# A change to a kernel

A Trainium2 kernel in Tile for eight cores. Each change is traced through the code before it is run; then its result is given, and at the end why.

## The inputs

From the reference program:

~~~python
D_MODEL = 1024
BATCH = 1
SEQ = 1024
DEPTH = 1
HEAD_DIM = 64
N_HEADS_A = 8
N_HEADS_B = 8
N_KV_B = 2
GQA_GROUP = N_HEADS_B // N_KV_B
D_A = N_HEADS_A * HEAD_DIM
D_B = N_HEADS_B * HEAD_DIM
D_KV_B = N_KV_B * HEAD_DIM
D_MIX = D_A + D_B
SPLITS = (D_A, 2 * D_A, 3 * D_A, 4 * D_A, 4 * D_A + D_B, 4 * D_A + D_B + D_KV_B, 4 * D_A + D_B + 2 * D_KV_B)
D_IN = 4 * D_A + 2 * D_B + 2 * D_KV_B
DIL_PATTERNS = ((128, 1), (512, 4), (2048, 16))
BLOCK = 128
GRID_W = 64
ROPE_THETA = 10000.0
N_BUCKETS = 32
MAX_DISTANCE = 1024
PLE_DIM = 256
EPS = 1e-6
NEG_INF = -1e30
kernel_name = "hybrid_dilated_gqa2drope_encoder_layer"
_drawn_inputs = setup_float32
def setup_float32(seed: int = 0) -> dict:
    key = jax.random.key(0)
    ks = jax.random.split(key, 13)
    f32 = jnp.float32
    x = jax.random.normal(ks[0], (BATCH, SEQ, D_MODEL), f32)
    p = jax.random.normal(ks[1], (DEPTH, BATCH, SEQ, PLE_DIM), f32)
    ln_g = 1.0 + 0.02 * jax.random.normal(ks[2], (DEPTH, D_MODEL), f32)
    w_in = jax.random.normal(ks[3], (DEPTH, D_MODEL, D_IN), f32) * D_MODEL ** -0.5
    qn_a = 1.0 + 0.02 * jax.random.normal(ks[4], (DEPTH, HEAD_DIM), f32)
    kn_a = 1.0 + 0.02 * jax.random.normal(ks[5], (DEPTH, HEAD_DIM), f32)
    qn_b = 1.0 + 0.02 * jax.random.normal(ks[6], (DEPTH, HEAD_DIM), f32)
    kn_b = 1.0 + 0.02 * jax.random.normal(ks[7], (DEPTH, HEAD_DIM), f32)
    w_out = jax.random.normal(ks[8], (DEPTH, D_MIX, D_MODEL), f32) * D_MIX ** -0.5
    w_ple = jax.random.normal(ks[9], (DEPTH, PLE_DIM, D_MODEL), f32) * PLE_DIM ** -0.5
    w_pgate = jax.random.normal(ks[10], (DEPTH, D_MODEL, D_MODEL), f32) * D_MODEL ** -0.5
    rel_bias = 0.5 * jax.random.normal(ks[11], (N_BUCKETS, N_HEADS_A), f32)
    return {"x": x, "p": p, "ln_g": ln_g, "w_in": w_in, "qn_a": qn_a, "kn_a": kn_a,
            "qn_b": qn_b, "kn_b": kn_b, "w_out": w_out, "w_ple": w_ple,
            "w_pgate": w_pgate, "rel_bias": rel_bias}
def setup_float32(seed=0):
    import zlib
    import numpy as np
    out = dict(_drawn_inputs(seed))
    spreads = {}
    factors = {'ln_g': 8.0,
     'qn_a': 8.0,
     'kn_a': 8.0,
     'qn_b': 8.0,
     'kn_b': 8.0,
     'rel_bias': 2.916,
     'p': 3.567,
     'w_ple': 3.582,
     'w_pgate': 5.101}
    for name, (base, spread) in spreads.items():
        noise = np.random.default_rng([zlib.crc32(name.encode()), seed]).standard_normal(out[name].shape)
        drawn = base * np.exp(spread * noise) if base else spread * noise
        out[name] = __import__('jax').numpy.asarray(drawn.astype(out[name].dtype))
    for name, factor in factors.items():
        out[name] = (out[name] * factor).astype(out[name].dtype)
    return out
def setup_inputs():
    return {k: jnp.asarray(v).astype(jnp.bfloat16) for k, v in setup_float32(0).items()}
~~~

## The kernel

This version passes the check below. Lines that stand in the diff are not repeated here, as marked.

~~~python
import math
import numpy as np
from concourse import mybir, bass
from concourse.kernels.custom_comms.mesh import tile_mesh_alltoall_device, tile_mesh_allgather_device
# ... lines 5 to 21 stand in the diff
    large = 8 + (np.log(nf / np.float32(8)) / np.float32(math.log(1024 / 8)) * np.float32(8)).astype(np.int32)
# ... lines 23 to 50 stand in the diff
    eye = np.eye(128, dtype=np.float32)
# ... lines 52 to 316 stand in the diff
~~~

## The check

Each version is built for the chip and then run in the instruction-level simulator with its race detector on. The run must end, and the outputs must be finite and agree with the reference within bounds. A version can fail by a data race, a semaphore race, a deadlock, NaN or inf, wrong values, a read of memory that it has not written, or a refusal by the build. The simulator fills memory that was never written with NaN and refuses most reads of bytes that still belong to an earlier tile. Tile gives a tile its slot at its first write; tiles of one tag take their slots in the order in which the code first writes them, while other ready work may be reordered; a deadlock over slots is found when the kernel is built.

## Change 1, to the kernel above

~~~diff
--- before.py
+++ after.py
@@ -5,17 +5,16 @@
 F = mybir.ActivationFunctionType
 A = mybir.AluOpType
 X = mybir.AxisListType
+ET = mybir.EngineType
 BF = mybir.dt.bfloat16
 FH = mybir.dt.float16
 F32 = mybir.dt.float32
 CORES = ("core_a", "core_b", "hbm")
 EPS = 1e-6
 MASK = -60000.0
+GROUPS = [list(range(8))]
 def input_shard_spec():
-    return {
-        "rel_bias": (None, CORES),
-        "p": (None, None, CORES, None),
-    }
+    return {"rel_bias": (None, CORES)}
 def _bucket(rel):
     n = np.abs(rel)
     nf = np.maximum(n, 8).astype(np.float32)
@@ -23,28 +22,29 @@
     large = np.minimum(large, 15)
     return np.where(rel > 0, 16, 0) + np.where(n < 8, n, large)
 def _bias_const():
-    d = np.arange(-1023, 1025)
-    c = (np.abs(d) <= 64).astype(int) + ((d % 4 == 0) & (np.abs(d) <= 256)) + ((d % 16 == 0) & (np.abs(d) <= 1023))
-    oh = np.zeros((33, 2048), np.float32)
-    oh[_bucket(d), np.arange(2048)] = 1.0
-    oh[32] = np.where(c > 0, np.log(np.maximum(c, 1)), MASK)
-    both = np.zeros((33, 2, 2048), np.float32)
-    both[:, 0] = oh
-    both[:, 1, :2047] = oh[:, :2047][:, ::-1]
-    return both.reshape(33, 4096).astype(np.float16)
+    o = np.zeros((33, 4, 512), np.float32)
+    i = np.arange(512) - 255
+    for s in range(4):
+        d = i if s < 2 else -i
+        if s % 2 == 0:
+            c = (np.abs(d) <= 64).astype(int)
+        else:
+            c = (np.abs(d) <= 64).astype(int) + (d % 4 == 0)
+            d = 4 * d
+        o[_bucket(d), s, np.arange(512)] = 1.0
+        o[32, s] = np.where(c > 0, np.log(np.maximum(c, 1)), MASK)
+    return o.reshape(33, 2048).astype(np.float16)
 def _rope_const():
     n = 16
     inv = (10000.0 ** (-np.arange(n, dtype=np.float32) / n)).astype(np.float32)
     t = np.arange(1024)
     ang = np.concatenate([(t // 64)[:, None] * inv, (t % 64)[:, None] * inv], -1).astype(np.float32)
-    cos, sin = np.cos(ang), np.sin(ang)
-    C = np.repeat(cos, 2, -1)
-    S = np.stack([-sin, sin], -1).reshape(1024, 64)
-    out = np.stack([C, S], 1)
-    return out.reshape(8, 128, 2, 64).transpose(1, 2, 0, 3).reshape(128, 1024).astype(np.float16)
+    out = np.stack([np.cos(ang), np.sin(ang)], 1)
+    return out.reshape(8, 128, 2, 32).transpose(1, 2, 0, 3).reshape(128, 512).astype(np.float16)
 def kernel(tc, ins, outs):
     nc = tc.nc
     pid = nc.sync.partition_id()
+    pidv = nc.vector.partition_id()
     x = ins["x"][0]
     w = ins["w_in"][0]
     V, S, G, T = nc.vector, nc.scalar, nc.gpsimd, nc.tensor
@@ -52,265 +52,410 @@
     ident_c = nc.inline_tensor(np.concatenate([eye, eye[::-1]], 1).astype(np.float16), name="ident_c")
     rope_c = nc.inline_tensor(_rope_const(), name="rope_c")
     bias_c = nc.inline_tensor(_bias_const(), name="bias_c")
-    bvec_d = nc.dram_tensor("bvec_d", [2, 2048], FH)
+    bvec_d = nc.dram_tensor("bvec_d", [4, 512], FH)
+    v_d = nc.dram_tensor("v_d", [1024, 65], FH)
     with tc.sbuf_pool(name="cst", bufs=1) as cst, tc.sbuf_pool(name="wk", bufs=2) as wk, \
-            tc.psum_pool(name="pA", bufs=3) as pA, tc.psum_pool(name="pS", bufs=2) as pS:
+            tc.psum_pool(name="pA", bufs=3) as pA, tc.psum_pool(name="pS", bufs=2) as pS, \
+            tc.manual_schedule(engines={ET.PE, ET.Activation, ET.DVE, ET.SP}):
+        def big():
+            return pA.tile([128, 1024], F32, name="a")
         idj = cst.tile([128, 256], FH, name="idj")
-        nc.sync.dma_start(out=idj[:], in_=ident_c[:])
         ident, anti = idj[:, 0:128], idj[:, 128:256]
-        identb = cst.tile([128, 128], BF, name="identb")
-        V.tensor_copy(identb[:], ident)
         gl = cst.tile([8, 128], BF, name="gl")
-        nc.scalar.dma_start(out=gl[:], in_=ins["ln_g"][0].rearrange("(k p) -> k p", p=128))
-        xs = [None] * 8
+        xT = cst.tile([128, 2, 8, 512], BF, name="xT")
         wraw = cst.tile([128, 8, 8, 64], BF, name="wraw")
         wv = w.rearrange("(k p) n -> p k n", p=128)
         pidq = pid // 4
-        def load_x(i):
-            xs[i] = cst.tile([128, 1024], BF, name=f"x{i}")
-            nc.sync.dma_start(out=xs[i][:], in_=x[i * 128:(i + 1) * 128, :])
+        wsrc = [pid * 64, pid * 64 + 2048, pid * 64 + 512, pidq * 64 + 2560,
+                pid * 64 + 1024, pid * 64 + 1536, pidq * 64 + 2688, pid * 64 + 2816]
         def load_w(c):
-            for k in (2 * c, 2 * c + 1):
-                nc.sync.dma_start(out=wraw[:, k, 0:4, :],
-                                  in_=wv[:, k, 0:2048].rearrange("p (j c) -> p j c", j=4)[:, :, bass.ds(pid * 64, 64)])
-                nc.sync.dma_start(out=wraw[:, k, 5:7, :],
-                                  in_=wv[:, k, 2560:2816].rearrange("p (j c) -> p j c", j=2)[:, :, bass.ds(pidq * 64, 64)])
-            nc.sync.dma_start(out=wraw[:, 2 * c:2 * c + 2, 4, :], in_=wv[:, 2 * c:2 * c + 2, bass.ds(pid * 64 + 2048, 64)])
-            nc.sync.dma_start(out=wraw[:, 2 * c:2 * c + 2, 7, :], in_=wv[:, 2 * c:2 * c + 2, bass.ds(pid * 64 + 2816, 64)])
-        load_x(0)
-        for c in range(4):
+            ks = slice(4 * c, 4 * c + 4)
+            for j, off in enumerate(wsrc):
+                nc.sync.dma_start(out=wraw[:, ks, j, :], in_=wv[:, ks, bass.ds(off, 64)])
+        def load_x(h, k):
+            nc.sync.dma_start_transpose(out=xT[:, h, k, :], in_=x[h * 512:(h + 1) * 512, k * 128:(k + 1) * 128])
+        nc.sync.dma_start(out=gl[:], in_=ins["ln_g"][0].rearrange("(k p) -> k p", p=128))
+        nc.sync.dma_start(out=idj[:], in_=ident_c[:])
+        for c in range(2):
+            for k in range(4 * c, 4 * c + 4):
+                load_x(0, k)
             load_w(c)
-            load_x(c + 1)
-        for i in range(5, 8):
-            load_x(i)
-        bias_s = cst.tile([33, 4096], FH, name="bias_s")
-        nc.scalar.dma_start(out=bias_s[:], in_=bias_c[:])
-        rb = cst.tile([33, 1], FH, name="rb")
+        for k in range(8):
+            load_x(1, k)
+        rope = cst.tile([128, 2, 8, 32], FH, name="rope")
+        G.dma_start(out=rope[:].rearrange("p a b c -> p (a b c)"), in_=rope_c[:])
+        gbc = cst.tile([128, 2, 64], BF, name="gbc")
+        G.dma_start(out=gbc[:, 0, :], in_=ins["qn_b"][0:1, :].broadcast_to([128, 64]))
+        G.dma_start(out=gbc[:, 1, :], in_=ins["kn_b"][0:1, :].broadcast_to([128, 64]))
+        ga2 = cst.tile([64, 2], BF, name="ga2")
+        G.dma_start(out=ga2[:, 0:1], in_=ins["qn_a"][0:1, :].rearrange("a d -> d a"))
+        G.dma_start(out=ga2[:, 1:2], in_=ins["kn_a"][0:1, :].rearrange("a d -> d a"))
         rbb = cst.tile([32, 1], BF, name="rbb")
-        nc.scalar.dma_start(out=rbb[:], in_=ins["rel_bias"][:, :])
-        G.memset(rb[:], 1.0)
-        V.tensor_copy(rb[0:32, :], rbb[:])
-        rope = cst.tile([128, 2, 8, 64], FH, name="rope")
-        nc.scalar.dma_start(out=rope[:].rearrange("p a b c -> p (a b c)"), in_=rope_c[:])
-        gbc = cst.tile([128, 2, 64], BF, name="gbc")
-        nc.scalar.dma_start(out=gbc[:, 0, :], in_=ins["qn_b"][0:1, :].broadcast_to([128, 64]))
-        nc.scalar.dma_start(out=gbc[:, 1, :], in_=ins["kn_b"][0:1, :].broadcast_to([128, 64]))
-        ga2 = cst.tile([64, 2], BF, name="ga2")
-        nc.scalar.dma_start(out=ga2[:, 0:1], in_=ins["qn_a"][0:1, :].rearrange("a d -> d a"))
-        nc.scalar.dma_start(out=ga2[:, 1:2], in_=ins["kn_a"][0:1, :].rearrange("a d -> d a"))
-        gA = cst.tile([64, 1], F32, name="gA")
-        V.scalar_tensor_tensor(gA[:], ga2[:, 0:1], 0.125, ga2[:, 1:2], A.mult, A.mult)
+        G.dma_start(out=rbb[:], in_=ins["rel_bias"][:, :])
+        bias_s = cst.tile([33, 2048], FH, name="bias_s")
+        G.dma_start(out=bias_s[:], in_=bias_c[:])
+        wz = cst.tile([128, 512], BF, name="wz")
+        V.memset(wz[:], 0.0)
+        warm = big()
+        for i in range(10):
+            T.matmul(warm[:, 0:512], wz[:, 0:128], wz[:], start=True, stop=True)
+        identb = cst.tile([128, 128], BF, name="identb")
+        V.tensor_copy(identb[:], ident)
         lg = cst.tile([128, 8], F32, name="lg")
         lgp = pS.tile([128, 8], BF, name="s")
         T.transpose(lgp[:], gl[:], identb[0:8, 0:8])
         V.tensor_copy(lg[:], lgp[:])
-        wt = cst.tile([128, 8, 512], FH, name="wt")
-        for k in range(8):
-            (V if k % 2 else G).tensor_scalar(wt[:, k, :], wraw[:, k].rearrange("p a b -> p (a b)"), lg[:, k:k + 1], None, A.mult)
         gsc = cst.tile([128, 2, 64], F32, name="gsc")
         G.tensor_scalar(gsc[:, 0, :], gbc[:, 0, :], 0.125, None, A.mult)
         G.tensor_copy(gsc[:, 1, :], gbc[:, 1, :])
         gsw = cst.tile([128, 2, 64], F32, name="gsw")
         gv = gsc[:].rearrange("p a (b c) -> p (a b) c", c=2)
         gw = gsw[:].rearrange("p a (b c) -> p (a b) c", c=2)
-        G.tensor_copy(gw[:, :, 0:1], gv[:, :, 1:2])
+        G.tensor_scalar(gw[:, :, 0:1], gv[:, :, 1:2], -1.0, None, A.mult)
         G.tensor_copy(gw[:, :, 1:2], gv[:, :, 0:1])
         RC = cst.tile([128, 8, 2, 64], FH, name="RC")
         RS = cst.tile([128, 8, 2, 64], FH, name="RS")
         for j in range(2):
-            G.tensor_tensor(RC[:, :, j, :], rope[:, 0], gsc[:, j:j + 1, :].broadcast_to([128, 8, 64]), A.mult)
-            G.tensor_tensor(RS[:, :, j, :], rope[:, 1], gsw[:, j:j + 1, :].broadcast_to([128, 8, 64]), A.mult)
-        brow = cst.tile([1, 4096], FH, name="brow")
-        for j in range(4):
-            bp = pA.tile([128, 1024], F32, name="a")
-            for h in range(2):
-                T.matmul(bp[0:1, h * 512:(h + 1) * 512], rb[:], bias_s[:, j * 1024 + h * 512:j * 1024 + (h + 1) * 512], start=True, stop=True)
-            S.copy(brow[:, j * 1024:(j + 1) * 1024], bp[0:1, :])
-        nc.scalar.dma_start(out=bvec_d[:].rearrange("a b -> (a b)").unsqueeze(0), in_=brow[:])
-        strips = []
-        for a in range(2):
-            st = cst.tile([128, 1920], FH, name=f"strip{a}")
-            src = bvec_d[a:a + 1, 0:1920]
-            src = bass.AP(src.tensor, src.offset, [[1, 128], [1, 1920]])
-            nc.scalar.dma_start(out=st[:], in_=src)
-            strips.append(st)
+            for c in range(2):
+                for dst, tb, gg in ((RC, 0, gsc), (RS, 1, gsw)):
+                    d = dst[:, :, j, :].rearrange("p t (d c) -> p t d c", c=2)[:, :, :, c]
+                    g1 = gg[:, j:j + 1, :].rearrange("p o (d c) -> p o d c", c=2)[:, :, :, c]
+                    G.tensor_tensor(d, rope[:, tb], g1.broadcast_to([128, 8, 32]), A.mult)
         qA = cst.tile([128, 1024], FH, name="qA")
         kA = cst.tile([128, 1024], FH, name="kA")
         qB = cst.tile([128, 1024], FH, name="qB")
         kB = cst.tile([128, 1024], FH, name="kB")
+        vg = cst.tile([128, 8, 2, 130], FH, name="vg")
         for t in (qA, kA):
             G.memset(t[64:128, :], 0.0)
         for t in (qB, kB):
             G.memset(t[0:64, :], 0.0)
         G.memset(kA[64:65, :], 1.0)
         G.memset(kB[0:1, :], 1.0)
-        vg = cst.tile([128, 8, 2, 130], FH, name="vg")
-        G.memset(vg[:], 1.0)
-        nh = cst.tile([128, 8], F32, name="nh")
-        G.memset(nh[:], -0.5)
-        ssx = cst.tile([128, 8], F32, name="ssx")
+        G.memset(vg[:, :, :, 64:65], 1.0)
+        wt = cst.tile([128, 8, 512], FH, name="wt")
+        sqx = cst.tile([128, 8, 512], BF, name="sqx")
+        ones = cst.tile([128, 1], BF, name="ones")
+        V.memset(ones[:], 1.0)
         msx = cst.tile([128, 8], F32, name="msx")
-        rx = cst.tile([128, 8], F32, name="rx")
         epx = cst.tile([128, 8], F32, name="epx")
-        rq = cst.tile([128, 8, 4], F32, name="rq")
+        rt = cst.tile([128, 4, 10], F32, name="rt")
         ssq = cst.tile([128, 8, 4], F32, name="ssq")
-        xT = cst.tile([128, 8, 8, 128], BF, name="xT")
-        qk = cst.tile([128, 8, 2, 2, 64], FH, name="qk")
-        for t in range(4):
-            pj = pA.tile([128, 2, 512], F32, name="a")
+        qk = cst.tile([128, 8, 4, 64], FH, name="qk")
+        pj = [None] * 4
+        def proj(t, k):
             for u in range(2):
                 i = 2 * t + u
-                junk = wk.tile([128, 1024], FH, name="junk")
-                S.activation(junk[:], xs[i][:], F.Square, accum_out=ssx[:, i:i + 1])
-                xp = pS.tile([128, 8, 128], BF, name="s")
+                T.matmul(pj[t][:, u * 512:(u + 1) * 512], xT[:, i // 4, k, (i % 4) * 128:(i % 4) * 128 + 128], wt[:, k, :],
+                         start=(k == 0), stop=(k == 7))
+        def rowstat(h):
+            mp = pS.tile([128, 4], F32, name="s")
+            for i in range(4):
                 for k in range(8):
-                    T.transpose(xp[:, k, :], xs[i][:, k * 128:(k + 1) * 128], identb[:])
-                V.tensor_copy(xT[:, i], xp[:])
-                for k in range(8):
-                    T.matmul(pj[:, u, :], xT[:, i, k, :], wt[:, k, :], start=(k == 0), stop=(k == 7))
+                    T.matmul(mp[:, i:i + 1], sqx[:, k, i * 128:(i + 1) * 128], ones[:], start=(k == 0), stop=(k == 7))
+            hs = slice(4 * h, 4 * h + 4)
+            V.tensor_scalar(msx[:, hs], mp[:], 1.0 / 1024, EPS, A.mult, A.add)
+            V.tensor_scalar(epx[:, hs], msx[:, hs], EPS, None, A.mult)
+        def s1(t):
+            sq = wk.tile([128, 2, 256], F32, name="sq")
+            S.activation(sq[:], pj[t][:].rearrange("p (u c) -> p u c", u=2)[:, :, 0:256], F.Square)
+            return sq
+        def s2(t, sq):
             sl = slice(2 * t, 2 * t + 2)
-            G.tensor_scalar(msx[:, sl], ssx[:, sl], 1.0 / 1024, EPS, A.mult, A.add)
-            G.tensor_tensor(rx[:, sl], msx[:, sl], nh[:, 0:2], A.pow)
-            G.tensor_scalar(epx[:, sl], msx[:, sl], EPS, None, A.mult)
-            pv = pj[:].rearrange("p u (b c) -> p u b c", b=2)
-            sq = wk.tile([128, 2, 2, 128], F32, name="sq")
-            for u in range(2):
-                S.activation(sq[:, u], pv[:, u, :, 0:128], F.Square)
-            V.tensor_reduce(ssq[:, sl, :], sq[:].rearrange("p u b (j d) -> p u (b j) d", d=64), X.X, A.add)
+            V.tensor_reduce(ssq[:, sl, :], sq[:].rearrange("p u (h d) -> p u h d", d=64), X.X, A.add)
+            V.scalar_tensor_tensor(rt[:, t, 0:8].rearrange("p (u h) -> p u h", u=2), ssq[:, sl, :], 1.0 / 64,
+                                   epx[:, sl].unsqueeze(2).broadcast_to([128, 2, 4]), A.mult, A.add)
+            V.tensor_copy(rt[:, t, 8:10], msx[:, sl])
+            S.activation(rt[:, t, :], rt[:, t, :], F.Sqrt)
+            V.reciprocal(rt[:, t, :], rt[:, t, :])
+        def s3(t):
+            sl = slice(2 * t, 2 * t + 2)
+            V.tensor_tensor(qk[:, sl].rearrange("p u h d -> p u (h d)").rearrange("p u (h d) -> p u h d", d=64),
+                            pj[t][:].rearrange("p (u c) -> p u c", u=2)[:, :, 0:256].rearrange("p u (h d) -> p u h d", d=64),
+                            rt[:, t, 0:8].rearrange("p (u h) -> p u h", u=2).unsqueeze(3).broadcast_to([128, 2, 4, 64]), A.mult)
             for u in range(2):
                 i = 2 * t + u
-                G.tensor_scalar(rq[:, i, :], ssq[:, i, :], 1.0 / 64, epx[:, i:i + 1], A.mult, A.add)
-            G.tensor_tensor(rq[:, sl, :], rq[:, sl, :], nh[:].rearrange('p (a b) -> p a b', a=2), A.pow)
+                S.activation(vg[:, i].rearrange("p b (j d) -> p (b j) d", d=65)[:, :, 0:64],
+                             pj[t][:, u * 512 + 256:(u + 1) * 512].rearrange("p (b d) -> p b d", d=64), F.Copy,
+                             scale=rt[:, t, 8 + u:9 + u])
+            qb = qk[:, sl].rearrange("p u (j b) d -> p u j b d", b=2)[:, :, :, 1, :]
+            t1 = wk.tile([128, 2, 2, 64], FH, name="t1")
+            t2 = wk.tile([128, 2, 2, 64], FH, name="t2")
+            V.tensor_tensor(t1[:], qb, RC[:, sl], A.mult)
             for u in range(2):
                 i = 2 * t + u
-                for b in range(2):
-                    V.tensor_tensor(qk[:, i, :, b, :], pv[:, u, b, 0:128].rearrange("p (j d) -> p j d", j=2),
-                                    rq[:, i, 2 * b:2 * b + 2].unsqueeze(2).broadcast_to([128, 2, 64]), A.mult)
-                S.activation(vg[:, i].rearrange("p b (j d) -> p b j d", d=65)[:, :, :, 0:64],
-                             pv[:, u, :, 128:256].rearrange("p b (j d) -> p b j d", d=64), F.Copy, scale=rx[:, i:i + 1])
-                qb = qk[:, i, :, 1, :]
-                t1 = wk.tile([128, 2, 64], FH, name="t1")
-                t2 = wk.tile([128, 2, 64], FH, name="t2")
-                V.tensor_tensor(t1[:], qb, RC[:, i], A.mult)
-                qs = qb.rearrange("p j (d c) -> p j d c", c=2)
-                t2v = t2[:].rearrange("p j (d c) -> p j d c", c=2)
+                qs = qk[:, i].rearrange("p (j b) (d c) -> p j b d c", b=2, c=2)[:, :, 1]
+                t2v = t2[:, u].rearrange("p j (d c) -> p j d c", c=2)
                 rsv = RS[:, i].rearrange("p j (d c) -> p j d c", c=2)
                 for c in range(2):
                     V.tensor_tensor(t2v[:, :, :, c], qs[:, :, :, 1 - c], rsv[:, :, :, c], A.mult)
-                V.tensor_tensor(qb, t1[:], t2[:], A.add)
+            V.tensor_tensor(qb, t1[:], t2[:], A.add)
+        def s4(t):
             for j, (dA, dB) in enumerate(((qA, qB), (kA, kB))):
                 tp = pS.tile([128, 256], FH, name="s")
                 for u in range(2):
-                    T.transpose(tp[:, u * 128:(u + 1) * 128], qk[:, 2 * t + u, j].rearrange("p b d -> p (b d)"), ident)
+                    T.transpose(tp[:, u * 128:(u + 1) * 128], qk[:, 2 * t + u, 2 * j:2 * j + 2].rearrange("p b d -> p (b d)"), ident)
                 cs = slice(t * 256, (t + 1) * 256)
                 if j == 0:
                     V.tensor_scalar(dA[0:64, cs], tp[0:64, :], gA[:], None, A.mult)
                 else:
                     V.tensor_copy(dA[0:64, cs], tp[0:64, :])
                 S.copy(dB[64:128, cs], tp[64:128, :])
+        pj[0] = big()
+        pj[1] = big()
+        for k in range(8):
+            V.tensor_scalar(wt[:, k, :], wraw[:, k].rearrange("p a b -> p (a b)"), lg[:, k:k + 1], None, A.mult)
+            S.activation(sqx[:, k, :], xT[:, 0, k, :], F.Square)
+            proj(0, k)
+            proj(1, k)
+        gA = cst.tile([64, 1], F32, name="gA")
+        V.scalar_tensor_tensor(gA[:], ga2[:, 0:1], 0.125, ga2[:, 1:2], A.mult, A.mult)
+        rb = cst.tile([33, 1], FH, name="rb")
+        V.memset(rb[:], 1.0)
+        V.tensor_copy(rb[0:32, :], rbb[:])
+        rowstat(0)
+        sq0 = s1(0)
+        sq1 = s1(1)
+        pj[2] = big()
+        for k in range(8):
+            proj(2, k)
+        s2(0, sq0)
+        s3(0)
+        s2(1, sq1)
+        for k in range(8):
+            S.activation(sqx[:, k, :], xT[:, 1, k, :], F.Square)
+        s3(1)
+        pj[3] = big()
+        for k in range(8):
+            proj(3, k)
+        rowstat(1)
+        s4(0)
+        s4(1)
+        sq2 = s1(2)
+        s2(2, sq2)
+        s3(2)
+        sq3 = s1(3)
+        s2(3, sq3)
+        s3(3)
+        brow = cst.tile([1, 2048], FH, name="brow")
+        for j in range(2):
+            bp = big()
+            for h in range(2):
+                T.matmul(bp[0:1, h * 512:(h + 1) * 512], rb[:], bias_s[:, j * 1024 + h * 512:j * 1024 + (h + 1) * 512], start=True, stop=True)
+            S.copy(brow[:, j * 1024:(j + 1) * 1024], bp[0:1, :])
+        nc.sync.dma_start(out=bvec_d[:].rearrange("a b -> (a b)").unsqueeze(0), in_=brow[:])
+        strips = cst.tile([128, 4, 384], FH, name="strips")
+        bsrc = bvec_d[0:1, 0:384]
+        nc.sync.dma_start(out=strips[:], in_=bass.AP(bsrc.tensor, bsrc.offset, [[1, 128], [512, 4], [1, 384]]))
+        s4(2)
+        s4(3)
+        nc.sync.dma_start(out=v_d[:].rearrange("(i p) c -> p i c", p=128), in_=vg[:, :, 0, 0:65])
+        vcl = cst.tile([128, 2, 4, 65], FH, name="vcl")
+        nc.sync.dma_start(out=vcl[:].rearrange("p g r c -> p g (r c)"), in_=v_d[:].rearrange("(g p r) c -> p g (r c)", g=2, r=4))
         wo = cst.tile([128, 8, 1024], BF, name="wo")
         nc.sync.dma_start(out=wo[0:64], in_=ins["w_out"][0, 0:512].rearrange("(k p) n -> p k n", p=64))
         nc.sync.dma_start(out=wo[64:128], in_=ins["w_out"][0, 512:1024].rearrange("(k p) n -> p k n", p=64))
-        wg = cst.tile([128, 8, 1024], BF, name="wg")
-        nc.sync.dma_start(out=wg[:], in_=ins["w_pgate"][0].rearrange("(k p) n -> p k n", p=128))
         wp = cst.tile([128, 2, 1024], BF, name="wp")
         nc.sync.dma_start(out=wp[:], in_=ins["w_ple"][0].rearrange("(k p) n -> p k n", p=128))
         pr = cst.tile([128, 256], BF, name="pr")
-        nc.sync.dma_start(out=pr[:], in_=ins["p"][0, 0])
-        xm = cst.tile([128, 1024], BF, name="xm")
-        nc.sync.dma_start(out=xm[:], in_=x[bass.ds(pid * 128, 128), :])
+        for h in range(2):
+            nc.sync.dma_start(out=pr[h * 64:(h + 1) * 64, :], in_=ins["p"][0, 0, bass.ds(pid * 64 + h * 512, 64), :])
+        wg = cst.tile([128, 8, 1024], BF, name="wg")
+        nc.sync.dma_start(out=wg[:], in_=ins["w_pgate"][0].rearrange("(k p) n -> p k n", p=128))
         sg = cst.tile([128, 8, 2, 64], FH, name="sg")
-        gview = vg[:, :, :, 65:129]
-        S.activation(sg[:], gview, F.Tanh, scale=0.5)
-        V.scalar_tensor_tensor(sg[:].rearrange("p a b c -> p (a b) c"), sg[:].rearrange("p a b c -> p (a b) c"), 1.0,
-                               gview.rearrange("p a b c -> p (a b) c"), A.add, A.mult)
-        mcol = cst.tile([128, 2, 8], FH, name="mcol")
+        mA = cst.tile([128, 2, 8], FH, name="mA")
+        mB = cst.tile([128, 8], FH, name="mB")
+        m23 = cst.tile([1, 1024], F32, name="m23")
         y = cst.tile([128, 8, 2, 64], BF, name="y")
         yT = cst.tile([128, 8, 128], BF, name="yT")
-        rden = cst.tile([128, 16], F32, name="rden")
-        for qh in range(2):
+        rden = cst.tile([128, 2, 8], F32, name="rden")
+        PA = cst.tile([128, 2, 8, 256], FH, name="PA")
+        accs = cst.tile([65, 1024], BF, name="accs")
+        def window(i):
+            return min(max(128 * i - 64, 0), 768)
+        def units(pat, g):
+            out = []
+            for n in range(4):
+                i = 4 * g + n
+                if pat == 0:
+                    s = window(i)
+                    out.append((slice(128 * i, 128 * i + 128), slice(s, s + 256), s - 128 * i + 128))
+                else:
+                    r, h = i // 2, i % 2
+                    out.append((slice(r + 512 * h, r + 512 * h + 509, 4), slice(r, r + 1021, 4), 128 - 128 * h))
+            return out
+        def band(pat, g, rev, lhs, rhs, kk):
+            sp = big()
+            us = units(pat, g)
             for b in range(2):
-                q_, k_ = ((qA, kA), (qB, kB))[b]
-                lo = 64 * b
-                for ii in range(4):
-                    i = qh * 4 + ii
-                    sp = pA.tile([128, 1024], F32, name="a")
-                    for h in range(2):
-                        o = sp[:, h * 512:(h + 1) * 512]
-                        T.matmul(o, q_[lo:lo + 64, i * 128:(i + 1) * 128], k_[lo:lo + 64, h * 512:(h + 1) * 512], start=True, stop=(b == 1))
-                        if b == 0:
-                            x0 = 896 - 128 * i + 512 * h
-                            T.matmul(o, anti, strips[0][:, x0:x0 + 512], start=False, stop=True)
-                    V.tensor_reduce(mcol[:, b, i:i + 1], sp[:], X.X, A.max)
-                mp = pS.tile([1, 512], F32, name="s")
-                for ii in range(4):
-                    i = qh * 4 + ii
-                    T.matmul(mp[:, ii * 128:(ii + 1) * 128], mcol[:, b, i:i + 1], ident, start=True, stop=True)
-                arow = 64 * (1 - b)
-                V.tensor_scalar(q_[arow:arow + 1, qh * 512:(qh + 1) * 512], mp[:], -1.0, None, A.mult)
-                P = wk.tile([128, 8, 512], FH, name="P")
-                for jj in range(4):
-                    sp = pA.tile([128, 1024], F32, name="a")
-                    for h in range(2):
-                        j = 2 * jj + h
-                        o = sp[:, h * 512:(h + 1) * 512]
-                        T.matmul(o, k_[:, j * 128:(j + 1) * 128], q_[:, qh * 512:(qh + 1) * 512], start=True, stop=(b == 1))
-                        if b == 0:
-                            x0 = 896 - 128 * j + 512 * qh
-                            T.matmul(o, anti, strips[1][:, x0:x0 + 512], start=False, stop=True)
-                    S.activation(P[:, 2 * jj:2 * jj + 2, :].rearrange("p a b -> p (a b)"), sp[:], F.Exp)
-                po = pS.tile([128, 4, 65], F32, name="s")
-                for ii in range(4):
-                    for j in range(8):
-                        T.matmul(po[:, ii, :], P[:, j, ii * 128:(ii + 1) * 128], vg[:, j, b, 0:65], start=(j == 0), stop=(j == 7))
-                for ii in range(4):
-                    i = qh * 4 + ii
-                    r = rden[:, b * 8 + i:b * 8 + i + 1]
-                    V.tensor_scalar(r, po[:, ii, 64:65], 2.0, None, A.mult)
-                    V.reciprocal(r, r)
-                    V.scalar_tensor_tensor(y[:, i, b, :], po[:, ii, 0:64], r, sg[:, i, b, :], A.mult, A.mult)
+                x0, x1 = us[2 * b][2], us[2 * b + 1][2]
+                st = strips[:, 2 * rev + pat, x0:x0 + 256]
+                st = bass.AP(st.tensor, st.offset, [list(st.ap[0]), [x1 - x0, 2], [1, 256]])
+                T.matmul(sp[:, b * 512:(b + 1) * 512], anti, st, start=True, stop=False, skip_group_check=True)
+                for n in (2 * b, 2 * b + 1):
+                    T.matmul(sp[:, n * 256:(n + 1) * 256], lhs[0:kk, us[n][0]], rhs[0:kk, us[n][1]], start=False,
+                             stop=(n % 2 == 1), skip_group_check=True)
+            return sp
+        def a_p1(pat, g):
+            sp = band(pat, g, 0, qA, kA, 64)
+            V.tensor_reduce(mA[:, pat, 4 * g:4 * g + 4], sp[:].rearrange("p (a b) -> p a b", a=4), X.X, A.max)
+        def a_p2(pat, g):
+            sp = band(pat, g, 1, kA, qA, 128)
+            S.activation(PA[:, pat, 4 * g:4 * g + 4, :].rearrange("p a b -> p (a b)"), sp[:], F.Exp)
+        def m_row(dst, cols):
+            for n in range(cols.shape[1]):
+                T.matmul(dst[:, n * 128:(n + 1) * 128], cols[:, n:n + 1], ident, start=True, stop=True)
+        def b_p1(i):
+            sp = big()
+            for h in range(2):
+                T.matmul(sp[:, h * 512:(h + 1) * 512], qB[64:128, i * 128:(i + 1) * 128], kB[64:128, h * 512:(h + 1) * 512], start=True, stop=True)
+            V.tensor_reduce(mB[:, i:i + 1], sp[:], X.X, A.max)
+        def b_row(h):
+            mp = pS.tile([1, 512], F32, name="s")
+            m_row(mp, mB[:, 4 * h:4 * h + 4])
+            S.mul(qB[0:1, h * 512:(h + 1) * 512], mp[:], -1.0)
+        def b_p2(h, P, jj):
+            sp = big()
+            for u in range(2):
+                j = 2 * jj + u
+                T.matmul(sp[:, u * 512:(u + 1) * 512], kB[:, j * 128:(j + 1) * 128], qB[:, h * 512:(h + 1) * 512], start=True, stop=True)
+            S.activation(P[:, 2 * jj:2 * jj + 2, :].rearrange("p a b -> p (a b)"), sp[:], F.Exp)
+        def finish(b, h, po):
+            r4 = rden[:, b, 4 * h:4 * h + 4]
+            V.tensor_scalar(r4, po[:, :, 64:65].rearrange("p a b -> p (a b)"), 2.0, None, A.mult)
+            V.reciprocal(r4, r4)
+            for n in range(4):
+                i = 4 * h + n
+                V.scalar_tensor_tensor(y[:, i, b, :], po[:, n, 0:64], rden[:, b, i:i + 1], sg[:, i, b, :], A.mult, A.mult)
+        def b_pv(h, P):
+            po = pS.tile([128, 4, 65], F32, name="s")
+            for n in range(4):
+                for j in range(8):
+                    T.matmul(po[:, n, :], P[:, j, n * 128:(n + 1) * 128], vg[:, j, 1, 0:65], start=(j == 0), stop=(j == 7))
+            finish(1, h, po)
+        def a_pv():
+            acc = big()
+            started = set()
+            def mm(c0, c1, step, lhsT, rhs):
+                bank = c0 // 512
+                T.matmul(acc[0:65, c0:c1:step], lhsT, rhs, start=(bank not in started), stop=True, skip_group_check=True)
+                started.add(bank)
+            for i in range(8):
+                r, g = i // 2, i % 2
+                for b in range(2):
+                    mm(512 * b + r, 512 * b + r + 509, 4, vcl[:, g, r, :], PA[:, 1, i, b * 128:(b + 1) * 128])
+            for j in range(8):
+                s = window(j)
+                cuts = [s] + [c for c in (512,) if s < c < s + 256] + [s + 256]
+                for c0, c1 in zip(cuts, cuts[1:]):
+                    mm(c0, c1, 1, vg[:, j, 0, 0:65], PA[:, 0, j, c0 - s:c1 - s])
+            V.tensor_copy(accs[:, 0:512], acc[0:65, 0:512])
+            S.copy(accs[:, 512:1024], acc[0:65, 512:1024])
+        def a_fin(h):
+            po = pS.tile([128, 4, 66], BF, name="s")
+            for n in range(4):
+                i = 4 * h + n
+                T.transpose(po[:, n, 0:65], accs[:, i * 128:(i + 1) * 128], identb[0:65, 0:65])
+            finish(0, h, po)
+        def y_t(h):
             yp = pS.tile([128, 4, 128], BF, name="s")
-            for ii in range(4):
-                i = qh * 4 + ii
-                T.transpose(yp[:, ii, :], y[:, i].rearrange("p a b -> p (a b)"), identb[:])
-            V.tensor_copy(yT[:, qh * 4:qh * 4 + 4, :], yp[:])
-        yr = cst.tile([128, 8, 128], BF, name="yr")
-        tile_mesh_alltoall_device(tc, yr[:], yT[:], replica_groups=[list(range(8))])
+            for n in range(4):
+                T.transpose(yp[:, n, :], y[:, 4 * h + n].rearrange("p a b -> p (a b)"), identb[:])
+            V.tensor_copy(yT[:, 4 * h:4 * h + 4, :], yp[:])
+        yr = [cst.tile([128, 8, 64], BF, name=f"yr{h}") for h in range(2)]
+        og = [cst.tile([64, 8, 1024], BF, name=f"og{h}") for h in range(2)]
+        for h in range(2):
+            V.tensor_copy(yr[h][:, 0, 0:4], rt[:, 3, 0:4])
+            V.tensor_copy(og[h][:, 0, 0:4], rt[0:64, 3, 0:4])
+        a_p1(1, 0)
+        a_p1(1, 1)
+        a_p1(0, 0)
+        gview = vg[:, :, :, 65:129].rearrange("p a b c -> p (a b) c")
+        sgv = sg[:].rearrange("p a b c -> p (a b) c")
+        S.activation(sgv, gview, F.Tanh, scale=0.5)
+        a_p1(0, 1)
+        mp23 = big()
+        m_row(mp23[0:1, :], mA[:, 1, :])
+        S.mul(m23[:].rearrange("a (p r) -> a r p", r=4), mp23[0:1, :].rearrange("a (r p) -> a r p", r=4), -1.0)
+        b_p1(0)
+        mp1 = big()
+        m_row(mp1[0:1, :], mA[:, 0, :])
+        V.scalar_tensor_tensor(qA[64:65, :], mp1[0:1, :], -1.0, m23[:], A.mult, A.min)
+        b_p1(1)
+        a_p2(1, 0)
+        a_p2(1, 1)
+        b_p1(2)
+        a_p2(0, 0)
+        b_p1(3)
+        a_p2(0, 1)
+        b_row(0)
+        V.scalar_tensor_tensor(sgv, sgv, 1.0, gview, A.add, A.mult)
+        PB = [wk.tile([128, 8, 512], FH, name="PB") for _ in range(2)]
+        b_p1(4)
+        b_p2(0, PB[0], 0)
+        a_pv()
+        b_p2(0, PB[0], 1)
+        b_p1(5)
+        a_fin(0)
+        b_p2(0, PB[0], 2)
+        b_p1(6)
+        b_p2(0, PB[0], 3)
+        a_fin(1)
+        b_p1(7)
+        b_pv(0, PB[0])
+        y_t(0)
+        b_row(1)
+        for jj in range(4):
+            b_p2(1, PB[1], jj)
         pT = cst.tile([128, 2, 128], BF, name="pT")
         pp = pS.tile([128, 2, 128], BF, name="s")
         for k in range(2):
             T.transpose(pp[:, k, :], pr[:, k * 128:(k + 1) * 128], identb[:])
         V.tensor_copy(pT[:], pp[:])
-        ple = cst.tile([128, 1024], F32, name="ple")
-        pl = pA.tile([128, 1024], F32, name="a")
-        for h in range(2):
+        ple = cst.tile([128, 8, 128], F32, name="ple")
+        pl = big()
+        for m in range(8):
             for k in range(2):
-                T.matmul(pl[:, h * 512:(h + 1) * 512], pT[:, k, :], wp[:, k, h * 512:(h + 1) * 512], start=(k == 0), stop=(k == 1))
-        S.mul(ple[:], pl[:], 0.5)
-        x1 = cst.tile([128, 1024], F32, name="x1")
-        x1b = cst.tile([128, 1024], BF, name="x1b")
-        xo = pA.tile([128, 1024], F32, name="a")
-        for h in range(2):
-            hs = slice(h * 512, (h + 1) * 512)
-            for k in range(8):
-                T.matmul(xo[:, hs], yr[:, k, :], wo[:, k, hs], start=(k == 0), stop=(k == 7))
-            V.tensor_tensor(x1b[:, hs], xo[:, hs], xm[:, hs], A.add)
-            V.tensor_tensor(x1[:, hs], xo[:, hs], xm[:, hs], A.add)
-        x1T = cst.tile([128, 8, 128], BF, name="x1T")
-        xp = pS.tile([128, 8, 128], BF, name="s")
-        for k in range(8):
-            T.transpose(xp[:, k, :], x1b[:, k * 128:(k + 1) * 128], identb[:])
-        V.tensor_copy(x1T[:], xp[:])
-        gp = pA.tile([128, 1024], F32, name="a")
-        og = cst.tile([128, 8, 1024], BF, name="og")
-        o = cst.tile([128, 1024], BF, name="o")
-        th = cst.tile([128, 1024], F32, name="th")
-        for h in range(2):
-            hs = slice(h * 512, (h + 1) * 512)
-            for k in range(8):
-                T.matmul(gp[:, hs], x1T[:, k, :], wg[:, k, hs], start=(k == 0), stop=(k == 7))
-            S.activation(th[:, hs], gp[:, hs], F.Tanh, scale=0.5)
-            V.scalar_tensor_tensor(th[:, hs], th[:, hs], 1.0, ple[:, hs], A.add, A.mult)
-            V.tensor_tensor(o[:, hs], th[:, hs], x1[:, hs], A.add)
-        tile_mesh_allgather_device(tc, og[:], o[:], "R p f -> S p R f", replica_groups=[list(range(8))])
-        nc.sync.dma_start(out=outs[0][0].rearrange("(r p) f -> p r f", p=128), in_=og[:])
+                T.matmul(pl[:, m * 128:(m + 1) * 128], wp[:, k, m * 128:(m + 1) * 128], pT[:, k, :], start=(k == 0), stop=(k == 1))
+        V.tensor_scalar(ple[:].rearrange("p a b -> p (a b)"), pl[:], 0.5, None, A.mult)
+        def a2a(h):
+            tile_mesh_alltoall_device(tc, yr[h][:], yT[:, 4 * h:4 * h + 4, :].rearrange("p a b -> p (a b)").rearrange("p (s f) -> p s f", s=8),
+                                      replica_groups=GROUPS)
+        def x1(h):
+            xo = pS.tile([128, 8, 64], F32, name="s")
+            for m in range(8):
+                for r in range(8):
+                    T.matmul(xo[:, m, :], wo[:, r, m * 128:(m + 1) * 128], yr[h][:, r, :], start=(r == 0), stop=(r == 7))
+            x1b = wk.tile([128, 8, 64], BF, name="x1b")
+            V.tensor_tensor(x1b[:], xo[:], xT[:, h, :, bass.ds(pidv * 64, 64)], A.add)
+            return x1b
+        def gate(h, x1b):
+            gp = pS.tile([128, 8, 64], F32, name="s")
+            for m in range(8):
+                for k in range(8):
+                    T.matmul(gp[:, m, :], wg[:, k, m * 128:(m + 1) * 128], x1b[:, k, :], start=(k == 0), stop=(k == 7))
+            th = wk.tile([128, 8, 64], F32, name="th")
+            S.activation(th[:], gp[:], F.Tanh, scale=0.5)
+            o = wk.tile([128, 8, 64], BF, name="o")
+            V.scalar_tensor_tensor(o[:], th[:], 1.0, ple[:, :, h * 64:(h + 1) * 64], A.add, A.mult)
+            return o
+        def final(h, x1b, o):
+            op = big()
+            for m in range(8):
+                T.matmul(op[0:64, m * 128:(m + 1) * 128], x1b[:, m, :], identb[:], start=True, stop=False)
+                T.matmul(op[0:64, m * 128:(m + 1) * 128], o[:, m, :], identb[:], start=False, stop=True)
+            ob = wk.tile([64, 1024], BF, name="ob")
+            S.copy(ob[:, 0:512], op[0:64, 0:512])
+            V.tensor_copy(ob[:, 512:1024], op[0:64, 512:1024])
+            tile_mesh_allgather_device(tc, og[h][:], ob[:], "R p f -> S p R f", replica_groups=GROUPS)
+            nc.sync.dma_start(out=outs[0][0, h * 512:(h + 1) * 512].rearrange("(r p) f -> p r f", p=64), in_=og[h][:])
+        a2a(0)
+        xb0 = x1(0)
+        b_pv(1, PB[1])
+        y_t(1)
+        a2a(1)
+        o0 = gate(0, xb0)
+        final(0, xb0, o0)
+        xb1 = x1(1)
+        o1 = gate(1, xb1)
+        final(1, xb1, o1)
~~~

### Trace

1. Hunks in order.
   - Constants: bias table 4×512, half rope, `p` no longer sharded.
   - Loads: x arrives by DMA transpose into `xT`; w columns are reordered.
   - `manual_schedule` covers PE, ACT, DVE and SP.
   - Statistics move to PE (`sqx`, `ones`) with Sqrt plus reciprocal in `rt`. `v_d`/`vcl` form a DRAM bounce.
   - Head A becomes two band patterns (`strips`, `PA`, `acc`).
   - The tail is transposed and split in halves with two all-to-alls and two all-gathers. Tags `a` (3 slots of 2 banks) and `s` (2 slots of 1 bank) stay.

2. Weight order. `wsrc` gives qA 0, qB 2048, kA 512, kB 2560, vA 1024, gate A 1536, vB 2688, gate B 2816, which matches SPLITS. Columns 0:256 of `pj` are q,q,k,k. Columns 256:512 are vA,gA,vB,gB, and the vg view `(b j) d` with d=65 puts them at 0:64 and 65:129. The memset of column 64 alone supplies the ones; column 129 is never read.

3. Norms. `rt` holds ssq/64 + EPS·msx, then 1/sqrt, equal to the exact q normalisation with the row scale folded in; `rt[:, t, 8:10]` holds msx and becomes the row scale. `rowstat` runs eight-matmul groups for 4 columns in one bank. Each group ends before the next `start`, which clears bits and not data, as the Trainium skill says of PSUM. Even RS is −g1·sin and odd RS is g0·sin, multiplied by the swapped element, so rope is right.

4. Band indices. The anti matmul yields bvec[127−m+x]. For pattern 0, x = c+s−128i+128, so the index minus 255 is key − query. For pattern 1, query index 128h+m and key index c give the same. Offsets x0: i=0 gives 128; i=1 to 6 give 64; i=7 gives 0. Pair steps are therefore −64, 0, 0, −64, and −128 for pattern 1; reads stay in 0..383. The strip DMA's last element is 127+1536+383=2046 of 2048. Reverse tables use −i with keys as rows, which is consistent.

5. Does the split count pairs twice? The old count was [|d|≤64] + [d%4, |d|≤256] + [d%16]. Pattern 0 carries the first term; pattern 1, in units of 4, carries the other two. The exponentials add in `acc`, so the sum is the same. The max row is `min(-mp1, m23)`, the negative of the larger max. `m23` permutes (r p) to (p r), matching query 4p+r.

6. PSUM bits in `band` and `a_pv`. In `band`, a 512-column `start=True` sets a whole bank, then two 256-column matmuls add. In `acc`, the first matmul of each bank writes columns 0,4,…; r=1 finds clear bits and overwrites; i=1 adds. By i=7 all 1024 columns are set, and the window matmuls add. Crossing windows j=3 (320..576) and j=4 (448..704) are cut at 512. The last slice end, 3+512+509=1024, is in bounds.

7. Are `vcl` reads covered? `v_d` is written whole from `vg[:, :, 0, 0:65]`, then read as token 512g+4p+r, matching unit i=2r+g. The write precedes the read in code on the same DRAM tensor, so Tile's tracking orders it, as with `bvec_d`. Queue order alone would not.

8. `a_fin` transposes 65 bf16 elements at a 132-byte pitch, an odd count. The Trainium skill on PSUM says the half-word after an odd run is zeroed. That is element 65, which the `66` pads and nobody reads.

9. Could program order on four engines deadlock over slots? Tag `a`: warm, pj0, pj1, then pj2 on warm's slot. pj3 needs pj0 freed, and `s3(0)` is issued before it. The `bp` pair needs pj1 and pj2 freed; `s3(1)` and `s3(2)` stand above. Later tiles (mp23, b_p1, mp1, acc, pl, op) each have their readers in code before the third following allocation. Tag `s`: xo of half 0 is read by `x1b` before po and yp. The PE wait for `yr[0]` depends on `y_t(0)`, issued earlier. `b_row(0)` follows b_p1 0 to 3, and `b_row(1)` follows 7. No cycle is formed.

10. SBUF space in bytes per partition, rounded to 32. Up to and including `identb`: 32064. Then lg, gsc, gsw, RC, RS reach 37216; q/k, vg, wt, sqx 65952; ones through qk 70432; gA, rb, brow, strips, vcl 78720; wo, wp, pr, wg 116096; sg through rden 126464; PA, accs, yr 138752; og 171520; pT, ple 176128. `wk`: sq 4096, t1 and t2 2048, PB 16384, x1b 2048, th 4096, o 2048, ob 4096 = 34816. The total is 210944 against 208 KiB = 212992, leaving 2048. It fits on printed tiles; the mesh helpers' own needs are not printed.

11. PSUM: 3×2 + 2×1 = 8 banks. xo and gp are 8·64·4 = 2048 bytes, one bank each.

12. Tail. The all-to-all sends 64-token blocks of half h to core s. `xT[:, h, :, ds(pidv*64,64)]` and `pr` rows pid·64+512h name the same tokens. yT partition b·64+d matches the `wo` halves. `op` adds `x1b` and `o` through the identity, with feature m·128+p becoming a column. All-gather rows (r p), p=64, restore half h. `ple` carries the 0.5 of the sigmoid.

13. Are `yr` and `og` safe as collective targets? The DVE copies from `rt` give each its slot early; each half has its own buffer. `yT` 4:8 is written after a2a(0) reads 0:4, so the bytes are disjoint. The helper's internal semaphores, now used twice per kind, are not printed.

14. Operand legality. Every transpose DMA is on SP, with 2-byte data and 1024-byte rows, so there is one transposing stream. GpSimd touches no PSUM. Each DVE instruction has at most one PSUM input: `m23`, `sg`, `rt` and `xT` are in SBUF. The ACT copy and DVE copy of `acc` use different banks. GpSimd zeroes the halves of the q/k tiles that `s4` does not write and sets the ones rows, in code before row 64 of `qA` is written, and tile tracking orders the accesses that overlap.

15. Rounding. bf16 `accs` and `x1b` add roughly 0.4 percent steps, comparable with the existing bf16 `y` and output. fp16 maxima were already in use.

16. Weighing: no certain fault is met. The riskiest new accesses are the residue-strided accumulation in `acc`, closed by `start=(bank not in started)`, and the SBUF total, closed by its 2048 spare bytes. Residual doubt lies in the unseen collective helper. The version is expected to pass.

Verdict before the run: it passes the check (chance of passing: 77 in 100).

### Result

The version passed the check.

## Why change 1 passed

A near version was refused by the build:

~~~text
ValueError: Not enough space for pool "wk" with 34 kb per partition, max_allocated=0 in MemoryType.SB. There was 27.84375 kb per partition left
Pool allocated at kernel.py:72
~~~

From that version to this one:

~~~diff
--- before.py
+++ after.py
@@ -135,5 +135,5 @@
         G.memset(vg[:, :, :, 64:65], 1.0)
         wt = cst.tile([128, 8, 512], FH, name="wt")
-        sqx = cst.tile([128, 2, 8, 512], BF, name="sqx")
+        sqx = cst.tile([128, 8, 512], BF, name="sqx")
         ones = cst.tile([128, 1], BF, name="ones")
         V.memset(ones[:], 1.0)
@@ -153,5 +153,5 @@
             for i in range(4):
                 for k in range(8):
-                    T.matmul(mp[:, i:i + 1], sqx[:, h, k, i * 128:(i + 1) * 128], ones[:], start=(k == 0), stop=(k == 7))
+                    T.matmul(mp[:, i:i + 1], sqx[:, k, i * 128:(i + 1) * 128], ones[:], start=(k == 0), stop=(k == 7))
             hs = slice(4 * h, 4 * h + 4)
             V.tensor_scalar(msx[:, hs], mp[:], 1.0 / 1024, EPS, A.mult, A.add)
@@ -206,5 +206,5 @@
         for k in range(8):
             V.tensor_scalar(wt[:, k, :], wraw[:, k].rearrange("p a b -> p (a b)"), lg[:, k:k + 1], None, A.mult)
-            S.activation(sqx[:, 0, k, :], xT[:, 0, k, :], F.Square)
+            S.activation(sqx[:, k, :], xT[:, 0, k, :], F.Square)
             proj(0, k)
             proj(1, k)
@@ -224,5 +224,5 @@
         s2(1, sq1)
         for k in range(8):
-            S.activation(sqx[:, 1, k, :], xT[:, 1, k, :], F.Square)
+            S.activation(sqx[:, k, :], xT[:, 1, k, :], F.Square)
         s3(1)
         pj[3] = big()
~~~

The easiest place to break was SBUF space, and `sqx = cst.tile([128, 8, 512], BF, name="sqx")` keeps it within the limit. The near version held `[128, 2, 8, 512]` in bf16: 16384 bytes per partition instead of 8192.

The message gives 34 KiB needed for pool `wk` and 27.84375 KiB left, so the near version is 6.15625 KiB short. Saving 8 KiB leaves 35.84375 KiB, and `wk` then fits with 1.84375 KiB (1888 bytes) spare. The deciding rule is the builder's space check in the message. The Trainium skill's SBUF page gives about 208 KiB usable.

The single buffer is then reused by both halves. `rowstat(0)`, whose matmuls read `sqx[:, k, i * 128:(i + 1) * 128]`, stands before the second-half `S.activation(sqx[:, k, :], xT[:, 1, k, :], F.Square)`, and `rowstat(1)` stands after it. Tile's access tracking turns that into a write-after-read wait from PE to ACT. The PE work that this wait needs is issued earlier, so no cycle forms.

The simulator run passed. A chip run is not run.

The trace in hindsight. Step 10 decided it. Recounted, the printed `cst` tiles come to 176128 bytes and `wk` to 34816, so its total of 210944 is right.

Its "leaving 2048" is false, and step 16 repeats the figure in "its 2048 spare bytes". The message implies 35.84375 KiB for `wk`, hence 1888 bytes spare; 160 bytes lie outside the printed tiles.

The trace never followed the reuse of `sqx` by the second half, which step 3 passes over.

The doubt in steps 10 and 13 about what the mesh helpers need rested on code not printed. The build and the run settle it for space and for the checker's races.

To carry over. When a change adds buffers near the SBUF limit, add up every pool in bytes, allowing for a little space outside the printed tiles. Where one buffer then serves two phases, check that the first phase's readers stand before the second phase's writes.
